# A change to a kernel

A Trainium2 kernel in Tile for eight cores. Each change is traced through the code before it is run; then its result is given, and at the end why.

## The inputs

From the reference program:

~~~python
D_MODEL = 1024
BATCH = 1
SEQ = 256
DEPTH = 1
N_MIXERS = 2
ATTN_HEADS = 8
HEAD_DIM = D_MODEL // ATTN_HEADS
MOBA_BLOCK = 256
MOBA_TOPK = 3
Q_CHUNK = 16
CONV_WIDTH = 3
FFN_HIDDEN = ((-(-8 * D_MODEL // 3) + 255) // 256) * 256
RMS_EPS = 1e-6
N_ATTN_LAYERS = (DEPTH + N_MIXERS - 1) // N_MIXERS
N_CONV_LAYERS = DEPTH // N_MIXERS
kernel_name = "moba_shortconv_hybrid_trunk"
_drawn_inputs = setup_float32
def setup_float32(seed: int = 0) -> dict:
    key = jax.random.key(0)
    ks = jax.random.split(key, 12)
    D, F = D_MODEL, FFN_HIDDEN
    na, nc = N_ATTN_LAYERS, N_CONV_LAYERS
    f32 = jnp.float32
    def w(k, shape, fan_in):
        return jax.random.normal(k, shape, f32) * (fan_in ** -0.5)
    def gain(k, shape):
        return 1.0 + 0.05 * jax.random.normal(k, shape, f32)
    return {
        "x": jax.random.normal(ks[0], (BATCH, SEQ, D), f32),
        "attn_norm": gain(ks[1], (na, D)),
        "attn_w_qkv": w(ks[2], (na, D, 3 * ATTN_HEADS * HEAD_DIM), D),
        "attn_w_o": w(ks[3], (na, ATTN_HEADS * HEAD_DIM, D), ATTN_HEADS * HEAD_DIM),
        "conv_norm": gain(ks[4], (nc, D)),
        "conv_w_in": w(ks[5], (nc, D, 3 * D), D),
        "conv_w": w(ks[6], (nc, CONV_WIDTH, D), CONV_WIDTH),
        "conv_w_out": w(ks[7], (nc, D, D), D),
        "ffn_norm": gain(ks[8], (DEPTH, D)),
        "ffn_w_in": w(ks[9], (DEPTH, D, 2 * F), D),
        "ffn_w_out": w(ks[10], (DEPTH, F, D), F),
        "final_norm": gain(ks[11], (D,)),
    }
def setup_float32(seed=0):
    import zlib
    import numpy as np
    out = dict(_drawn_inputs(seed))
    spreads = {}
    factors = {'attn_norm': 2.971, 'ffn_norm': 3.823}
    for name, (base, spread) in spreads.items():
        noise = np.random.default_rng([zlib.crc32(name.encode()), seed]).standard_normal(out[name].shape)
        drawn = base * np.exp(spread * noise) if base else spread * noise
        out[name] = __import__('jax').numpy.asarray(drawn.astype(out[name].dtype))
    for name, factor in factors.items():
        out[name] = (out[name] * factor).astype(out[name].dtype)
    return out
def setup_inputs():
    return {k: jnp.asarray(v).astype(jnp.bfloat16) for k, v in setup_float32(0).items()}
~~~

## The kernel

This version passes the check below.

~~~python
import concourse.bass as bass
import concourse.tile as tile
from concourse import mybir
BF = mybir.dt.bfloat16
F32 = mybir.dt.float32
I32 = mybir.dt.int32
AF = mybir.ActivationFunctionType
OP = mybir.AluOpType
AX = mybir.AxisListType
D = 1024
S = 256
NT = 2
FC = 352
EPS = 1e-6
SCALE = 128 ** -0.5
NEG = -1e30
MESH = ("core_a", "core_b", "hbm")
def input_shard_spec():
    return {
        "attn_w_o": (None, None, MESH),
        "ffn_w_out": (None, None, MESH),
        "final_norm": (MESH,),
    }
def kernel(tc, ins, outs):
    nc = tc.nc
    x = ins["x"]
    out = outs[0]
    pid = nc.sync.partition_id()
    with (
        tc.sbuf_pool(name="w", bufs=1) as wp,
        tc.sbuf_pool(name="act", bufs=1) as ap,
        tc.sbuf_pool(name="tmp", bufs=2) as tp,
        tc.psum_pool(name="ps", bufs=6) as pp,
        tc.psum_pool(name="pt", bufs=2) as pt,
    ):
        xs = [wp.tile([128, D], BF, name=f"x{h}") for h in range(NT)]
        for h in range(NT):
            (nc.sync if h == 0 else nc.scalar).dma_start(out=xs[h][:], in_=x[0, h * 128:(h + 1) * 128, :])
        ga = wp.tile([128, 8], BF, name="ga")
        gf = wp.tile([128, 8], BF, name="gf")
        with nc.allow_non_contiguous_dma(reason="norm gains"):
            nc.scalar.dma_start(out=ga[:], in_=ins["attn_norm"][0, :].rearrange("(k p) -> p k", p=128))
            nc.scalar.dma_start(out=gf[:], in_=ins["ffn_norm"][0, :].rearrange("(k p) -> p k", p=128))
        gfin = wp.tile([128, 128], BF, name="gfin")
        nc.scalar.dma_start(out=gfin[:], in_=ins["final_norm"][:].unsqueeze(0).to_broadcast([128, 128]))
        wq = wp.tile([128, 3, 8, 128], BF, name="wq")
        wqv = ins["attn_w_qkv"][0, :, :].rearrange("(k p) c -> p k c", p=128)
        for t in range(3):
            nc.sync.dma_start(out=wq[:, t, :, :], in_=wqv[:, :, bass.ds(pid * 128 + t * D, 128)])
        xo = wp.tile([128, NT, 128], BF, name="xo")
        nc.sync.dma_start(out=xo[:], in_=x[0, :, bass.ds(pid * 128, 128)].rearrange("(h p) c -> p h c", p=128))
        wo = wp.tile([128, 8, 128], BF, name="wo")
        nc.sync.dma_start(out=wo[:], in_=ins["attn_w_o"][0, :, :].rearrange("(k p) c -> p k c", p=128))
        wi = wp.tile([128, 8, 2, FC], BF, name="wi")
        wiv = ins["ffn_w_in"][0, :, :].rearrange("(k p) c -> p k c", p=128)
        for t in range(2):
            nc.sync.dma_start(out=wi[:, :, t, :], in_=wiv[:, :, bass.ds(pid * FC + t * 2816, FC)])
        wx = wp.tile([128, 3, 8, 128], BF, name="wx")
        wxv = ins["ffn_w_out"][0, :, :].rearrange("(r f) c -> f r c", r=8)
        for j in range(3):
            n = min(128, FC - j * 128)
            nc.sync.dma_start(out=wx[:n, j, :, :], in_=wxv[j * 128:j * 128 + n, :, :])
        ident = wp.tile([128, 128], BF, name="ident")
        nc.gpsimd.memset(ident[:], 1.0)
        nc.gpsimd.affine_select(out=ident[:], in_=ident[:], pattern=[[-1, 128]], compare_op=OP.is_equal, fill=0.0,
                                base=0, channel_multiplier=1)
        mask = wp.tile([128, 128], BF, name="mask")
        nc.gpsimd.memset(mask[:], 0.0)
        nc.gpsimd.affine_select(out=mask[:], in_=mask[:], pattern=[[-1, 128]], compare_op=OP.is_ge, fill=NEG,
                                base=0, channel_multiplier=1)
        ones = wp.tile([128, 1], BF, name="ones")
        nc.vector.memset(ones[:], 1.0)
        nhalf = wp.tile([128, 1], F32, name="nhalf")
        nc.vector.memset(nhalf[:], -0.5)
        warm = wp.tile([128, 1], F32, name="warm")
        nc.scalar.activation(warm[:], nhalf[:], AF.Exp)
        gff = wp.tile([128, 8], F32, name="gff")
        nc.vector.tensor_copy(gff[:], gf[:])
        def rstd_of(dst, ss):
            v = tp.tile([128, 1], F32, name="var")
            nc.gpsimd.tensor_scalar(v[:], ss, 1.0 / D, EPS, OP.mult, OP.add)
            nc.gpsimd.tensor_tensor(dst, v[:], nhalf[:], OP.pow)
        xT = wp.tile([128, 8, S], BF, name="xT")
        for h in range(NT):
            junk = tp.tile([128, D], BF, name="junk")
            ss = tp.tile([128, 1], F32, name="ss")
            if h == 0:
                nc.scalar.activation(junk[:], xs[h][:], AF.Square, accum_out=ss[:])
            else:
                nc.vector.tensor_tensor_reduce(junk[:], xs[h][:], xs[h][:], 1.0, 0.0, OP.mult, OP.add, ss[:])
            r = tp.tile([128, 1], F32, name="r")
            rstd_of(r[:], ss[:])
            xn = tp.tile([128, D], BF, name="xn")
            nc.vector.tensor_scalar(xn[:], xs[h][:], r[:], None, OP.mult)
            tps = pt.tile([128, 8, 128], BF, name="tps")
            for k in range(8):
                nc.tensor.transpose(tps[:, k, :], xn[:, k * 128:(k + 1) * 128], ident[:])
            nc.vector.tensor_tensor(xT[:, :, h * 128:(h + 1) * 128], tps[:], ga[:].unsqueeze(2).to_broadcast([128, 8, 128]),
                                    OP.mult)
        xoT = wp.tile([128, NT, 128], BF, name="xoT")
        tps = pt.tile([128, 8, 128], BF, name="tps")
        for h in range(NT):
            nc.tensor.transpose(tps[:, h, :], xo[:, h, :], ident[:])
        nc.scalar.copy(xoT[:], tps[:, 0:2, :])
        q = wp.tile([128, S], BF, name="q")
        kk = wp.tile([128, S], BF, name="kk")
        v = wp.tile([128, NT, 128], BF, name="v")
        for t, dst in ((0, q), (1, kk)):
            acc = pp.tile([128, 512], F32, name="acc")
            for k in range(8):
                nc.tensor.matmul(acc[:, 0:S], wq[:, t, k, :], xT[:, k, :], start=k == 0, stop=k == 7)
            if t == 0:
                nc.scalar.copy(dst[:], acc[:, 0:S])
            else:
                nc.vector.tensor_copy(dst[:], acc[:, 0:S])
        for h in range(NT):
            acc = pp.tile([128, 512], F32, name="acc")
            for k in range(8):
                nc.tensor.matmul(acc[:, 0:128], xT[:, k, h * 128:(h + 1) * 128], wq[:, 2, k, :], start=k == 0, stop=k == 7)
            nc.scalar.copy(v[:, h, :], acc[:, 0:128])
        atA = [wp.tile([128, 8, 128], BF, name=f"atA{h}") for h in range(NT)]
        x1A = [wp.tile([128, 8, 128], BF, name=f"x1A{h}") for h in range(NT)]
        stA = [wp.tile([128, 8, 1], F32, name=f"stA{h}") for h in range(NT)]
        acA = [wp.tile([128, 8, 384], BF, name=f"acA{h}") for h in range(NT)]
        fiA = [wp.tile([128, 8, 65], I32, name=f"fiA{h}") for h in range(NT)]
        shared = [t[:] for t in (*atA, *x1A, *stA, *acA, *fiA)]
        with tc.collective(replica_groups=[list(range(8))], shared_outs=shared, sems=10) as cc:
            sems = list(cc.sems)
            def bcast(dst, src):
                sem = sems.pop()
                inc = cc.remote_dma_broadcast_einops(dst, src, remote_sem=sem, repeat="R p f -> S p R f")
                cc.wait_inc(sem, inc, acquire=[dst])
            for h in range(NT):
                nk = (h + 1) * 128
                sps = pp.tile([128, 512], F32, name="acc")
                if h:
                    nc.tensor.matmul(sps[:, 0:128], q[:, 128:256], kk[:, 0:128], start=True, stop=True)
                nc.tensor.matmul(sps[:, nk - 128:nk], ident[:], mask[:], start=True, stop=False)
                nc.tensor.matmul(sps[:, nk - 128:nk], q[:, h * 128:(h + 1) * 128], kk[:, nk - 128:nk], start=False, stop=True)
                mx = tp.tile([128, 1], F32, name="mx")
                nc.vector.reduce_max(mx[:], sps[:, 0:nk], axis=AX.X)
                nc.vector.tensor_scalar(mx[:], mx[:], -SCALE, None, OP.mult)
                p = tp.tile([128, 256], BF, name="p")
                sm = tp.tile([128, 1], F32, name="sm")
                nc.scalar.activation(p[:, 0:nk], sps[:, 0:nk], AF.Exp, bias=mx[:], scale=SCALE, accum_out=sm[:])
                nc.vector.reciprocal(sm[:], sm[:])
                nc.vector.tensor_scalar(p[:, 0:nk], p[:, 0:nk], sm[:], None, OP.mult)
                tps = pt.tile([128, 8, 128], BF, name="tps")
                for j in range(h + 1):
                    nc.tensor.transpose(tps[:, j, :], p[:, j * 128:(j + 1) * 128], ident[:])
                pT = tp.tile([128, 2, 128], BF, name="pT")
                nc.vector.tensor_copy(pT[:, 0:h + 1, :], tps[:, 0:h + 1, :])
                acc = pp.tile([128, 512], F32, name="acc")
                for j in range(h + 1):
                    nc.tensor.matmul(acc[:, 0:128], v[:, j, :], pT[:, j, :], start=j == 0, stop=j == h)
                at = tp.tile([128, 128], BF, name="at")
                nc.vector.tensor_copy(at[:], acc[:, 0:128])
                bcast(atA[h][:], at[:])
            for k in range(8):
                nc.vector.tensor_scalar(wi[:, k, :, :], wi[:, k, :, :], gff[:, k:k + 1], None, OP.mult)
            x1b = [None] * NT
            for h in range(NT):
                acc = pp.tile([128, 512], F32, name="acc")
                for k in range(8):
                    nc.tensor.matmul(acc[:, 0:128], wo[:, k, :], atA[h][:, k, :], start=k == 0, stop=k == 7)
                b = tp.tile([128, 128], BF, name="x1b")
                x1b[h] = b
                nc.vector.tensor_tensor(b[:], acc[:, 0:128], xoT[:, h, :], OP.add)
                bcast(x1A[h][:], b[:])
                sq = tp.tile([128, 128], BF, name="sq")
                nc.scalar.activation(sq[:], b[:], AF.Square)
                sacc = pp.tile([128, 512], F32, name="acc")
                nc.tensor.matmul(sacc[:, 0:1], sq[:], ones[:], start=True, stop=True)
                st = tp.tile([128, 1], F32, name="st")
                nc.vector.tensor_copy(st[:], sacc[:, 0:1])
                bcast(stA[h][:], st[:])
            for h in range(NT):
                g = pp.tile([128, 512], F32, name="acc")
                u = pp.tile([128, 512], F32, name="acc")
                for k in range(8):
                    nc.tensor.matmul(g[:, 0:FC], x1A[h][:, k, :], wi[:, k, 0, :], start=k == 0, stop=k == 7)
                    nc.tensor.matmul(u[:, 0:FC], x1A[h][:, k, :], wi[:, k, 1, :], start=k == 0, stop=k == 7)
                ss = tp.tile([128, 1], F32, name="ss2")
                nc.vector.reduce_sum(ss[:], stA[h][:, :, 0], axis=AX.X)
                r = tp.tile([128, 1], F32, name="r2")
                rstd_of(r[:], ss[:])
                hr = tp.tile([128, 1], F32, name="hr")
                nc.vector.tensor_scalar(hr[:], r[:], 0.5, None, OP.mult)
                hr2 = tp.tile([128, 1], F32, name="hr2")
                nc.vector.tensor_tensor(hr2[:], hr[:], r[:], OP.mult)
                t = tp.tile([128, FC], F32, name="t")
                nc.scalar.activation(t[:], g[:, 0:FC], AF.Tanh, scale=hr[:])
                a = tp.tile([128, FC], F32, name="a")
                nc.vector.scalar_tensor_tensor(a[:], t[:], 1.0, g[:, 0:FC], OP.add, OP.mult)
                b = tp.tile([128, 384], BF, name="b")
                nc.vector.scalar_tensor_tensor(b[:, 0:FC], a[:], hr2[:], u[:, 0:FC], OP.mult, OP.mult)
                nc.vector.memset(b[:, FC:384], 0.0)
                tps = pt.tile([128, 8, 128], BF, name="tps")
                for j in range(3):
                    nc.tensor.transpose(tps[:, j, :], b[:, j * 128:(j + 1) * 128], ident[:])
                bT = tp.tile([128, 384], BF, name="bT")
                nc.vector.tensor_copy(bT[:], tps[:, 0:3, :].rearrange("p j t -> p (j t)"))
                bcast(acA[h][:], bT[:])
            for h in range(NT):
                acc = pp.tile([128, 512], F32, name="acc")
                nc.tensor.matmul(acc[:, 0:128], x1b[h][:], ident[:], start=True, stop=False)
                for j in range(3):
                    n = min(128, FC - j * 128)
                    for r in range(8):
                        nc.tensor.matmul(acc[:, 0:128], acA[h][:n, r, j * 128:(j + 1) * 128], wx[:n, j, r, :],
                                         start=False, stop=j == 2 and r == 7)
                fi = tp.tile([128, 65], I32, name="fi")
                junk2 = tp.tile([128, 128], BF, name="junk2")
                nc.scalar.activation(junk2[:], acc[:, 0:128], AF.Square, accum_out=fi[:, 64:65].bitcast(F32))
                nc.vector.tensor_tensor(fi[:, 0:64].bitcast(BF), acc[:, 0:128], gfin[:], OP.mult)
                bcast(fiA[h][:], fi[:])
            for h in range(NT):
                ss = tp.tile([128, 1], F32, name="ss3")
                nc.vector.reduce_sum(ss[:], fiA[h][:, :, 64:65].bitcast(F32).rearrange("p r o -> p (r o)"), axis=AX.X)
                r = tp.tile([128, 1], F32, name="r3")
                rstd_of(r[:], ss[:])
                o = tp.tile([128, 8, 128], BF, name="o")
                nc.vector.tensor_scalar(o[:], fiA[h][:, :, 0:64].bitcast(BF), r[:], None, OP.mult)
                nc.sync.dma_start(out=out[0, h * 128:(h + 1) * 128, :], in_=o[:].rearrange("p r c -> p (r c)"))
~~~

## The check

Each version is built for the chip and then run in the instruction-level simulator with its race detector on. The run must end, and the outputs must be finite and agree with the reference within bounds. A version can fail by a data race, a semaphore race, a deadlock, NaN or inf, wrong values, a read of memory that it has not written, or a refusal by the build. The simulator fills memory that was never written with NaN and refuses most reads of bytes that still belong to an earlier tile. Tile gives a tile its slot at its first write; tiles of one tag take their slots in the order in which the code first writes them, while other ready work may be reordered; a deadlock over slots is found when the kernel is built.

## Change 1, to the kernel above

~~~diff
--- before.py
+++ after.py
@@ -7,10 +7,12 @@
 AF = mybir.ActivationFunctionType
 OP = mybir.AluOpType
 AX = mybir.AxisListType
+ET = mybir.EngineType
 D = 1024
 S = 256
 NT = 2
 FC = 352
+FJ = ((0, 128), (128, 128), (256, 96))
 EPS = 1e-6
 SCALE = 128 ** -0.5
 NEG = -1e30
@@ -19,6 +21,7 @@
     return {
         "attn_w_o": (None, None, MESH),
         "ffn_w_out": (None, None, MESH),
+        "ffn_norm": (None, MESH),
         "final_norm": (MESH,),
     }
 def kernel(tc, ins, outs):
@@ -26,27 +29,34 @@
     x = ins["x"]
     out = outs[0]
     pid = nc.sync.partition_id()
+    def after(inst, other):
+        tc.add_manual_dep(inst.ins, other.ins.name,
+                          mybir.DependencyInfo(mybir.DependencyClass.Sync, mybir.DependencyReason.DATA), reason="pace")
     with (
         tc.sbuf_pool(name="w", bufs=1) as wp,
-        tc.sbuf_pool(name="act", bufs=1) as ap,
         tc.sbuf_pool(name="tmp", bufs=2) as tp,
-        tc.psum_pool(name="ps", bufs=6) as pp,
+        tc.psum_pool(name="ps", bufs=5) as pp,
         tc.psum_pool(name="pt", bufs=2) as pt,
+        tc.psum_pool(name="pw", bufs=1) as pw,
+        tc.manual_schedule(engines={ET.PE, ET.DVE, ET.Activation, ET.Pool, ET.SP}),
     ):
+        def acc_tile():
+            return pp.tile([128, 512], F32, name="acc")
+        def tps_tile():
+            return pt.tile([128, 8, 128], BF, name="tps")
         xs = [wp.tile([128, D], BF, name=f"x{h}") for h in range(NT)]
-        for h in range(NT):
-            (nc.sync if h == 0 else nc.scalar).dma_start(out=xs[h][:], in_=x[0, h * 128:(h + 1) * 128, :])
-        ga = wp.tile([128, 8], BF, name="ga")
-        gf = wp.tile([128, 8], BF, name="gf")
-        with nc.allow_non_contiguous_dma(reason="norm gains"):
-            nc.scalar.dma_start(out=ga[:], in_=ins["attn_norm"][0, :].rearrange("(k p) -> p k", p=128))
-            nc.scalar.dma_start(out=gf[:], in_=ins["ffn_norm"][0, :].rearrange("(k p) -> p k", p=128))
-        gfin = wp.tile([128, 128], BF, name="gfin")
-        nc.scalar.dma_start(out=gfin[:], in_=ins["final_norm"][:].unsqueeze(0).to_broadcast([128, 128]))
+        gn = wp.tile([8, 128], BF, name="gn")
+        gn2 = wp.tile([1, 128], BF, name="gn2")
+        nc.sync.dma_start(out=gn[:], in_=ins["attn_norm"][0, :].rearrange("(k p) -> k p", p=128))
+        nc.sync.dma_start(out=xs[0][:], in_=x[0, 0:128, :])
+        nc.sync.dma_start(out=xs[1][:], in_=x[0, 128:256, :])
         wq = wp.tile([128, 3, 8, 128], BF, name="wq")
         wqv = ins["attn_w_qkv"][0, :, :].rearrange("(k p) c -> p k c", p=128)
-        for t in range(3):
-            nc.sync.dma_start(out=wq[:, t, :, :], in_=wqv[:, :, bass.ds(pid * 128 + t * D, 128)])
+        for c in range(2):
+            for t in range(3):
+                nc.sync.dma_start(out=wq[:, t, c * 4:c * 4 + 4, :],
+                                  in_=wqv[:, c * 4:c * 4 + 4, bass.ds(pid * 128 + t * D, 128)])
+        nc.sync.dma_start(out=gn2[:], in_=ins["ffn_norm"][0:1, :])
         xo = wp.tile([128, NT, 128], BF, name="xo")
         nc.sync.dma_start(out=xo[:], in_=x[0, :, bass.ds(pid * 128, 128)].rearrange("(h p) c -> p h c", p=128))
         wo = wp.tile([128, 8, 128], BF, name="wo")
@@ -55,11 +65,24 @@
         wiv = ins["ffn_w_in"][0, :, :].rearrange("(k p) c -> p k c", p=128)
         for t in range(2):
             nc.sync.dma_start(out=wi[:, :, t, :], in_=wiv[:, :, bass.ds(pid * FC + t * 2816, FC)])
+        gfin = wp.tile([128, 128], BF, name="gfin")
+        nc.sync.dma_start(out=gfin[:], in_=ins["final_norm"][:].unsqueeze(0).to_broadcast([128, 128]))
         wx = wp.tile([128, 3, 8, 128], BF, name="wx")
         wxv = ins["ffn_w_out"][0, :, :].rearrange("(r f) c -> f r c", r=8)
-        for j in range(3):
-            n = min(128, FC - j * 128)
-            nc.sync.dma_start(out=wx[:n, j, :, :], in_=wxv[j * 128:j * 128 + n, :, :])
+        def load_wx(j, q, dep):
+            f0, n = FJ[j]
+            d = nc.sync.dma_start(out=wx[:n, j, q * 4:q * 4 + 4, :], in_=wxv[f0:f0 + n, q * 4:q * 4 + 4, :])
+            after(d, dep)
+        zer = wp.tile([128, 512], BF, name="zer")
+        nc.vector.memset(zer[:], 0.0)
+        ones = wp.tile([128, 1], BF, name="ones")
+        nc.vector.memset(ones[:], 1.0)
+        nhalf = wp.tile([128, 2], F32, name="nhalf")
+        nc.vector.memset(nhalf[:], -0.5)
+        epst = wp.tile([128, 1], F32, name="epst")
+        nc.vector.memset(epst[:], EPS)
+        warm = wp.tile([128, 1], F32, name="warm")
+        nc.scalar.activation(warm[:], epst[:], AF.Exp)
         ident = wp.tile([128, 128], BF, name="ident")
         nc.gpsimd.memset(ident[:], 1.0)
         nc.gpsimd.affine_select(out=ident[:], in_=ident[:], pattern=[[-1, 128]], compare_op=OP.is_equal, fill=0.0,
@@ -68,157 +91,194 @@
         nc.gpsimd.memset(mask[:], 0.0)
         nc.gpsimd.affine_select(out=mask[:], in_=mask[:], pattern=[[-1, 128]], compare_op=OP.is_ge, fill=NEG,
                                 base=0, channel_multiplier=1)
-        ones = wp.tile([128, 1], BF, name="ones")
-        nc.vector.memset(ones[:], 1.0)
-        nhalf = wp.tile([128, 1], F32, name="nhalf")
-        nc.vector.memset(nhalf[:], -0.5)
-        warm = wp.tile([128, 1], F32, name="warm")
-        nc.scalar.activation(warm[:], nhalf[:], AF.Exp)
-        gff = wp.tile([128, 8], F32, name="gff")
-        nc.vector.tensor_copy(gff[:], gf[:])
-        def rstd_of(dst, ss):
-            v = tp.tile([128, 1], F32, name="var")
-            nc.gpsimd.tensor_scalar(v[:], ss, 1.0 / D, EPS, OP.mult, OP.add)
-            nc.gpsimd.tensor_tensor(dst, v[:], nhalf[:], OP.pow)
+        identf = wp.tile([128, 128], F32, name="identf")
+        nc.gpsimd.tensor_copy(identf[:], ident[:])
+        wps = pw.tile([128, 512], F32, name="wps")
+        def spin(n, cols=512):
+            for _ in range(n):
+                nc.tensor.matmul(wps[:, 0:cols], zer[:, 0:128], zer[:, 0:cols], start=True, stop=True)
+        spin(8)
+        g9 = wp.tile([128, 9], F32, name="g9")
+        ss = wp.tile([128, 2], F32, name="ss")
         xT = wp.tile([128, 8, S], BF, name="xT")
+        tx = [None, None]
+        gps = tps_tile()
+        nc.tensor.transpose(gps[:, 0, 0:8], gn[:], ident[0:8, 0:8])
+        nc.vector.tensor_copy(g9[:, 0:8], gps[:, 0, 0:8])
         for h in range(NT):
+            tx[h] = tps_tile()
+            for k in range(8):
+                nc.tensor.transpose(tx[h][:, k, :], xs[h][:, k * 128:(k + 1) * 128], ident[:])
             junk = tp.tile([128, D], BF, name="junk")
-            ss = tp.tile([128, 1], F32, name="ss")
-            if h == 0:
-                nc.scalar.activation(junk[:], xs[h][:], AF.Square, accum_out=ss[:])
-            else:
-                nc.vector.tensor_tensor_reduce(junk[:], xs[h][:], xs[h][:], 1.0, 0.0, OP.mult, OP.add, ss[:])
-            r = tp.tile([128, 1], F32, name="r")
-            rstd_of(r[:], ss[:])
-            xn = tp.tile([128, D], BF, name="xn")
-            nc.vector.tensor_scalar(xn[:], xs[h][:], r[:], None, OP.mult)
-            tps = pt.tile([128, 8, 128], BF, name="tps")
-            for k in range(8):
-                nc.tensor.transpose(tps[:, k, :], xn[:, k * 128:(k + 1) * 128], ident[:])
-            nc.vector.tensor_tensor(xT[:, :, h * 128:(h + 1) * 128], tps[:], ga[:].unsqueeze(2).to_broadcast([128, 8, 128]),
-                                    OP.mult)
-        xoT = wp.tile([128, NT, 128], BF, name="xoT")
-        tps = pt.tile([128, 8, 128], BF, name="tps")
+            nc.scalar.activation(junk[:], xs[h][:], AF.Square, accum_out=ss[:, h:h + 1])
+            n = 8 if h == 0 else 6
+            nc.vector.tensor_tensor(xT[:, 0:n, h * 128:(h + 1) * 128], tx[h][:, 0:n, :],
+                                    g9[:, 0:n].unsqueeze(2).to_broadcast([128, n, 128]), OP.mult)
+            for k in range(n, 8):
+                nc.scalar.activation(xT[:, k, h * 128:(h + 1) * 128], tx[h][:, k, :], AF.Copy, scale=g9[:, k:k + 1])
+        r = wp.tile([128, 2], F32, name="r")
+        var = wp.tile([128, 2], F32, name="var")
+        nc.gpsimd.tensor_scalar(var[:], ss[:], 1.0 / D, EPS, OP.mult, OP.add)
+        nc.gpsimd.tensor_tensor(r[:], var[:], nhalf[:], OP.pow)
+        sr = wp.tile([128, 2], F32, name="sr")
+        nc.gpsimd.tensor_scalar(sr[:], r[:], SCALE, None, OP.mult)
+        nsr = wp.tile([128, 2], F32, name="nsr")
+        nc.gpsimd.tensor_scalar(nsr[:], r[:], -SCALE, None, OP.mult)
+        qa, ka = acc_tile(), acc_tile()
+        va = [acc_tile(), acc_tile()]
+        rb = wp.tile([128, S], F32, name="rb")
+        for c in range(2):
+            for t, dst in ((0, qa), (1, ka)):
+                for k in range(c * 4, c * 4 + 4):
+                    nc.tensor.matmul(dst[:, 0:S], wq[:, t, k, :], xT[:, k, :], start=k == 0, stop=k == 7)
+            for h in range(NT):
+                for k in range(c * 4, c * 4 + 4):
+                    nc.tensor.matmul(va[h][:, 0:128], xT[:, k, h * 128:(h + 1) * 128], wq[:, 2, k, :], start=k == 0, stop=k == 7)
+            if c == 0:
+                rps = acc_tile()
+                for h in range(NT):
+                    nc.tensor.matmul(rps[:, h * 128:(h + 1) * 128], r[:, h:h + 1].to_broadcast([128, 128]), identf[:],
+                                     start=True, stop=True)
+                nc.scalar.copy(rb[:], rps[:, 0:S])
+        q = wp.tile([128, S], F32, name="q")
+        kk = wp.tile([128, S], F32, name="kk")
+        v = wp.tile([128, NT, 128], BF, name="v")
+        nc.scalar.copy(q[:], qa[:, 0:S])
+        nc.vector.tensor_tensor(kk[:], ka[:, 0:S], rb[:], OP.mult)
         for h in range(NT):
-            nc.tensor.transpose(tps[:, h, :], xo[:, h, :], ident[:])
-        nc.scalar.copy(xoT[:], tps[:, 0:2, :])
-        q = wp.tile([128, S], BF, name="q")
-        kk = wp.tile([128, S], BF, name="kk")
-        v = wp.tile([128, NT, 128], BF, name="v")
-        for t, dst in ((0, q), (1, kk)):
-            acc = pp.tile([128, 512], F32, name="acc")
-            for k in range(8):
-                nc.tensor.matmul(acc[:, 0:S], wq[:, t, k, :], xT[:, k, :], start=k == 0, stop=k == 7)
-            if t == 0:
-                nc.scalar.copy(dst[:], acc[:, 0:S])
-            else:
-                nc.vector.tensor_copy(dst[:], acc[:, 0:S])
-        for h in range(NT):
-            acc = pp.tile([128, 512], F32, name="acc")
-            for k in range(8):
-                nc.tensor.matmul(acc[:, 0:128], xT[:, k, h * 128:(h + 1) * 128], wq[:, 2, k, :], start=k == 0, stop=k == 7)
-            nc.scalar.copy(v[:, h, :], acc[:, 0:128])
+            nc.scalar.activation(v[:, h, :], va[h][:, 0:128], AF.Copy, scale=r[:, h:h + 1])
         atA = [wp.tile([128, 8, 128], BF, name=f"atA{h}") for h in range(NT)]
         x1A = [wp.tile([128, 8, 128], BF, name=f"x1A{h}") for h in range(NT)]
         stA = [wp.tile([128, 8, 1], F32, name=f"stA{h}") for h in range(NT)]
-        acA = [wp.tile([128, 8, 384], BF, name=f"acA{h}") for h in range(NT)]
+        acA = [[wp.tile([n, 8, 128], BF, name=f"acA{h}{j}") for j, (_, n) in enumerate(FJ)] for h in range(NT)]
         fiA = [wp.tile([128, 8, 65], I32, name=f"fiA{h}") for h in range(NT)]
-        shared = [t[:] for t in (*atA, *x1A, *stA, *acA, *fiA)]
-        with tc.collective(replica_groups=[list(range(8))], shared_outs=shared, sems=10) as cc:
+        shared = [t[:] for t in (*atA, *x1A, *stA, *acA[0], *acA[1], *fiA)]
+        with tc.collective(replica_groups=[list(range(8))], shared_outs=shared, sems=14) as cc:
             sems = list(cc.sems)
             def bcast(dst, src):
                 sem = sems.pop()
                 inc = cc.remote_dma_broadcast_einops(dst, src, remote_sem=sem, repeat="R p f -> S p R f")
                 cc.wait_inc(sem, inc, acquire=[dst])
+                return cc.last_trigger
+            sps = [acc_tile(), acc_tile()]
+            p = [wp.tile([128, (h + 1) * 128], BF, name=f"p{h}") for h in range(NT)]
+            sm = [wp.tile([128, 1], F32, name=f"sm{h}") for h in range(NT)]
             for h in range(NT):
                 nk = (h + 1) * 128
-                sps = pp.tile([128, 512], F32, name="acc")
                 if h:
-                    nc.tensor.matmul(sps[:, 0:128], q[:, 128:256], kk[:, 0:128], start=True, stop=True)
-                nc.tensor.matmul(sps[:, nk - 128:nk], ident[:], mask[:], start=True, stop=False)
-                nc.tensor.matmul(sps[:, nk - 128:nk], q[:, h * 128:(h + 1) * 128], kk[:, nk - 128:nk], start=False, stop=True)
+                    nc.tensor.matmul(sps[h][:, 0:128], q[:, 128:256], kk[:, 0:128], start=True, stop=True)
+                nc.tensor.matmul(sps[h][:, nk - 128:nk], ident[:], mask[:], start=True, stop=False)
+                nc.tensor.matmul(sps[h][:, nk - 128:nk], q[:, h * 128:(h + 1) * 128], kk[:, nk - 128:nk], start=False, stop=True)
+            for h in range(NT):
+                nk = (h + 1) * 128
                 mx = tp.tile([128, 1], F32, name="mx")
-                nc.vector.reduce_max(mx[:], sps[:, 0:nk], axis=AX.X)
-                nc.vector.tensor_scalar(mx[:], mx[:], -SCALE, None, OP.mult)
-                p = tp.tile([128, 256], BF, name="p")
-                sm = tp.tile([128, 1], F32, name="sm")
-                nc.scalar.activation(p[:, 0:nk], sps[:, 0:nk], AF.Exp, bias=mx[:], scale=SCALE, accum_out=sm[:])
-                nc.vector.reciprocal(sm[:], sm[:])
-                nc.vector.tensor_scalar(p[:, 0:nk], p[:, 0:nk], sm[:], None, OP.mult)
-                tps = pt.tile([128, 8, 128], BF, name="tps")
+                nc.vector.reduce_max(mx[:], sps[h][:, 0:nk], axis=AX.X)
+                nmx = tp.tile([128, 1], F32, name="nmx")
+                nc.vector.tensor_tensor(nmx[:], mx[:], nsr[:, h:h + 1], OP.mult)
+                nc.scalar.activation(p[h][:], sps[h][:, 0:nk], AF.Exp, bias=nmx[:], scale=sr[:, h:h + 1], accum_out=sm[h][:])
+            at = [wp.tile([128, 128], BF, name=f"at{h}") for h in range(NT)]
+            trig = []
+            for h in range(NT):
+                nc.vector.reciprocal(sm[h][:], sm[h][:])
+                nc.vector.tensor_scalar(p[h][:], p[h][:], sm[h][:], None, OP.mult)
+            for h in range(NT):
+                tps = tps_tile()
                 for j in range(h + 1):
-                    nc.tensor.transpose(tps[:, j, :], p[:, j * 128:(j + 1) * 128], ident[:])
+                    nc.tensor.transpose(tps[:, j, :], p[h][:, j * 128:(j + 1) * 128], ident[:])
                 pT = tp.tile([128, 2, 128], BF, name="pT")
-                nc.vector.tensor_copy(pT[:, 0:h + 1, :], tps[:, 0:h + 1, :])
-                acc = pp.tile([128, 512], F32, name="acc")
+                (nc.vector.tensor_copy if h else nc.scalar.copy)(pT[:, 0:h + 1, :], tps[:, 0:h + 1, :])
+                acc = acc_tile()
                 for j in range(h + 1):
                     nc.tensor.matmul(acc[:, 0:128], v[:, j, :], pT[:, j, :], start=j == 0, stop=j == h)
-                at = tp.tile([128, 128], BF, name="at")
-                nc.vector.tensor_copy(at[:], acc[:, 0:128])
-                bcast(atA[h][:], at[:])
-            for k in range(8):
-                nc.vector.tensor_scalar(wi[:, k, :, :], wi[:, k, :, :], gff[:, k:k + 1], None, OP.mult)
+                (nc.vector.tensor_copy if h else nc.scalar.copy)(at[h][:], acc[:, 0:128])
+                trig.append(bcast(atA[h][:], at[h][:]))
+            for j in range(2):
+                load_wx(0, j, trig[1])
+            xoT = wp.tile([128, NT, 128], BF, name="xoT")
+            xoG = wp.tile([128, NT, 128], F32, name="xoG")
+            tps = tps_tile()
+            nc.tensor.transpose(tps[:, 2, 0:1], gn2[:], ident[0:1, 0:1])
+            for h in range(NT):
+                nc.tensor.transpose(tps[:, h, :], xo[:, h, :], ident[:])
+            nc.vector.tensor_copy(g9[:, 8:9], tps[:, 2, 0:1])
+            nc.vector.tensor_copy(xoT[:], tps[:, 0:2, :])
+            nc.vector.tensor_scalar(xoG[:], xoT[:], g9[:, 8:9], None, OP.mult)
+            spin(4)
             x1b = [None] * NT
             for h in range(NT):
-                acc = pp.tile([128, 512], F32, name="acc")
+                acc = acc_tile()
                 for k in range(8):
                     nc.tensor.matmul(acc[:, 0:128], wo[:, k, :], atA[h][:, k, :], start=k == 0, stop=k == 7)
-                b = tp.tile([128, 128], BF, name="x1b")
+                xg = wp.tile([128, 128], BF, name=f"xg{h}")
+                nc.vector.scalar_tensor_tensor(xg[:], acc[:, 0:128], g9[:, 8:9], xoG[:, h, :], OP.mult, OP.add)
+                tr = bcast(x1A[h][:], xg[:])
+                b = wp.tile([128, 128], BF, name=f"x1b{h}")
                 x1b[h] = b
                 nc.vector.tensor_tensor(b[:], acc[:, 0:128], xoT[:, h, :], OP.add)
-                bcast(x1A[h][:], b[:])
                 sq = tp.tile([128, 128], BF, name="sq")
                 nc.scalar.activation(sq[:], b[:], AF.Square)
-                sacc = pp.tile([128, 512], F32, name="acc")
+                sacc = acc_tile()
                 nc.tensor.matmul(sacc[:, 0:1], sq[:], ones[:], start=True, stop=True)
-                st = tp.tile([128, 1], F32, name="st")
-                nc.vector.tensor_copy(st[:], sacc[:, 0:1])
+                st = wp.tile([128, 1], F32, name=f"st{h}")
+                nc.scalar.copy(st[:], sacc[:, 0:1])
                 bcast(stA[h][:], st[:])
-            for h in range(NT):
-                g = pp.tile([128, 512], F32, name="acc")
-                u = pp.tile([128, 512], F32, name="acc")
-                for k in range(8):
-                    nc.tensor.matmul(g[:, 0:FC], x1A[h][:, k, :], wi[:, k, 0, :], start=k == 0, stop=k == 7)
-                    nc.tensor.matmul(u[:, 0:FC], x1A[h][:, k, :], wi[:, k, 1, :], start=k == 0, stop=k == 7)
-                ss = tp.tile([128, 1], F32, name="ss2")
-                nc.vector.reduce_sum(ss[:], stA[h][:, :, 0], axis=AX.X)
-                r = tp.tile([128, 1], F32, name="r2")
-                rstd_of(r[:], ss[:])
-                hr = tp.tile([128, 1], F32, name="hr")
-                nc.vector.tensor_scalar(hr[:], r[:], 0.5, None, OP.mult)
-                hr2 = tp.tile([128, 1], F32, name="hr2")
-                nc.vector.tensor_tensor(hr2[:], hr[:], r[:], OP.mult)
-                t = tp.tile([128, FC], F32, name="t")
-                nc.scalar.activation(t[:], g[:, 0:FC], AF.Tanh, scale=hr[:])
-                a = tp.tile([128, FC], F32, name="a")
-                nc.vector.scalar_tensor_tensor(a[:], t[:], 1.0, g[:, 0:FC], OP.add, OP.mult)
-                b = tp.tile([128, 384], BF, name="b")
-                nc.vector.scalar_tensor_tensor(b[:, 0:FC], a[:], hr2[:], u[:, 0:FC], OP.mult, OP.mult)
-                nc.vector.memset(b[:, FC:384], 0.0)
-                tps = pt.tile([128, 8, 128], BF, name="tps")
-                for j in range(3):
-                    nc.tensor.transpose(tps[:, j, :], b[:, j * 128:(j + 1) * 128], ident[:])
-                bT = tp.tile([128, 384], BF, name="bT")
-                nc.vector.tensor_copy(bT[:], tps[:, 0:3, :].rearrange("p j t -> p (j t)"))
-                bcast(acA[h][:], bT[:])
-            for h in range(NT):
-                acc = pp.tile([128, 512], F32, name="acc")
+            for j in range(1, 3):
+                for qq in range(2):
+                    load_wx(j, qq, tr)
+            spin(4)
+            hr = wp.tile([128, 2], F32, name="hr")
+            hr2 = wp.tile([128, 2], F32, name="hr2")
+            for h in range(NT):
+                s2 = tp.tile([128, 1], F32, name="s2")
+                nc.vector.reduce_sum(s2[:], stA[h][:, :, 0], axis=AX.X)
+                v2 = tp.tile([128, 1], F32, name="v2")
+                nc.gpsimd.tensor_scalar(v2[:], s2[:], 1.0 / D, EPS, OP.mult, OP.add)
+                r2 = tp.tile([128, 1], F32, name="r2")
+                nc.gpsimd.tensor_tensor(r2[:], v2[:], nhalf[:, 0:1], OP.pow)
+                nc.vector.tensor_scalar(hr[:, h:h + 1], r2[:], 0.5, None, OP.mult)
+                nc.vector.tensor_tensor(hr2[:, h:h + 1], hr[:, h:h + 1], r2[:], OP.mult)
+                pend = None
+                for j, (f0, n) in enumerate(FJ):
+                    gu = acc_tile()
+                    guv = gu[:, 0:2 * n].rearrange("p (t n) -> p t n", t=2)
+                    for k in range(8):
+                        nc.tensor.matmul(guv, x1A[h][:, k, :], wi[:, k, :, f0:f0 + n], start=k == 0, stop=k == 7)
+                    t = tp.tile([128, 128], F32, name="t")
+                    nc.scalar.activation(t[:, 0:n], gu[:, 0:n], AF.Tanh, scale=hr[:, h:h + 1])
+                    a = tp.tile([128, 128], F32, name="a")
+                    nc.vector.scalar_tensor_tensor(a[:, 0:n], t[:, 0:n], 1.0, gu[:, 0:n], OP.add, OP.mult)
+                    b = tp.tile([128, 128], BF, name="b")
+                    nc.vector.scalar_tensor_tensor(b[:, 0:n], a[:, 0:n], hr2[:, h:h + 1], gu[:, n:2 * n], OP.mult, OP.mult)
+                    def finish(h=h, j=j, n=n, b=b):
+                        tps = tps_tile()
+                        nc.tensor.transpose(tps[:n, 0, :], b[:, 0:n], ident[:])
+                        bT = wp.tile([n, 128], BF, name=f"bT{h}{j}")
+                        nc.scalar.copy(bT[:], tps[:n, 0, :])
+                        bcast(acA[h][j][:], bT[:])
+                    if pend:
+                        pend()
+                    pend = finish
+                pend()
+            nc.scalar.activation(warm[:], epst[:], AF.Sqrt)
+            for h in range(NT):
+                acc = acc_tile()
                 nc.tensor.matmul(acc[:, 0:128], x1b[h][:], ident[:], start=True, stop=False)
-                for j in range(3):
-                    n = min(128, FC - j * 128)
-                    for r in range(8):
-                        nc.tensor.matmul(acc[:, 0:128], acA[h][:n, r, j * 128:(j + 1) * 128], wx[:n, j, r, :],
-                                         start=False, stop=j == 2 and r == 7)
-                fi = tp.tile([128, 65], I32, name="fi")
+                for j, (f0, n) in enumerate(FJ):
+                    for rr in range(8):
+                        nc.tensor.matmul(acc[:, 0:128], acA[h][j][:, rr, :], wx[:n, j, rr, :],
+                                         start=False, stop=j == 2 and rr == 7)
+                fi = wp.tile([128, 65], I32, name=f"fi{h}")
                 junk2 = tp.tile([128, 128], BF, name="junk2")
                 nc.scalar.activation(junk2[:], acc[:, 0:128], AF.Square, accum_out=fi[:, 64:65].bitcast(F32))
                 nc.vector.tensor_tensor(fi[:, 0:64].bitcast(BF), acc[:, 0:128], gfin[:], OP.mult)
                 bcast(fiA[h][:], fi[:])
             for h in range(NT):
-                ss = tp.tile([128, 1], F32, name="ss3")
-                nc.vector.reduce_sum(ss[:], fiA[h][:, :, 64:65].bitcast(F32).rearrange("p r o -> p (r o)"), axis=AX.X)
-                r = tp.tile([128, 1], F32, name="r3")
-                rstd_of(r[:], ss[:])
+                s3 = tp.tile([128, 1], F32, name="s3")
+                nc.vector.reduce_sum(s3[:], fiA[h][:, :, 64:65].bitcast(F32).rearrange("p r o -> p (r o)"), axis=AX.X)
+                sd = tp.tile([128, 1], F32, name="sd")
+                nc.scalar.activation(sd[:], s3[:], AF.Sqrt, bias=epst[:], scale=1.0 / D)
+                r3 = tp.tile([128, 1], F32, name="r3")
+                nc.vector.reciprocal(r3[:], sd[:])
                 o = tp.tile([128, 8, 128], BF, name="o")
-                nc.vector.tensor_scalar(o[:], fiA[h][:, :, 0:64].bitcast(BF), r[:], None, OP.mult)
+                nc.vector.tensor_scalar(o[:], fiA[h][:, :, 0:64].bitcast(BF), r3[:], None, OP.mult)
                 nc.sync.dma_start(out=out[0, h * 128:(h + 1) * 128, :], in_=o[:].rearrange("p r c -> p (r c)"))
~~~

### Trace

1. The diff in order.
   - Constants: adds `ET` and `FJ`, and shards `ffn_norm` over `MESH`.
   - Pools: drops `act`, sets `ps` to 5 and adds `pw` 1. Manual schedule covers PE, DVE, Activation, Pool and SP.
   - Loads: everything moves to `nc.sync`. The gains arrive as `gn [8,128]` and `gn2 [1,128]`, `wq` in six pieces, and `wx` in six paced by `after`.
   - Constants in SBUF: `zer`, `nhalf [128,2]`, `epst`, `identf`. `spin` writes `wps`.
   - Norm 1: raw `xs` is transposed, `g9` applied, and `r` deferred into `rb`, `sr`, `nsr` and the `v` scale. `q` and `kk` become F32.
   - Collective: `acA` splits into six tiles, with `sems=14`. Attention loops are split.
   - FFN: the gain moves from `wi` into `xg`, with per-`j` `gu` tiles and a deferred `finish`.
   - End: Sqrt and reciprocal replace pow.

2. PSUM banks. `acc` is 512 x 4 = 2048 bytes and `tps` is 8 x 128 x 2 = 2048 bytes, one bank each. 5 + 2 + 1 = 8, the whole memory.

3. `acc` slots under a fixed order. First writes run `qa`, `ka`, `va[0]`, `va[1]`, `rps`, then `sps[0]`. The sixth needs one of these five free: the last reader of `rps` is `nc.scalar.copy(rb[:], rps[:, 0:S])`, written before. `sps[1]` needs another, such as that of `qa`, whose last reader is `nc.scalar.copy(q[:], qa[:, 0:S])`; its first matmul also reads `kk`, whose multiply needs `rb`, copied from `rps` during c=0. The next `acc` takes one of the others: `ka` is read by the `kk` multiply and `va[0]` by the Copy into `v`, both written earlier. No consumer stands behind the write it releases.

4. `tps` slots. `gps`, `tx[0]` and `tx[1]` share two. `tx[1]` needs `gps` released, and `nc.vector.tensor_copy(g9[:, 0:8], ...)` precedes. The xo tile and each `finish` tile likewise have their readers right after their writes.

5. Do the split accumulations survive? For c=0, k=0..3 opens `qa`, `ka`, `va[0]` and `va[1]`, each in its own bank. c=1 continues with k=4..7, `start` false, and no other start hits those banks. In `rps`, the second `start=True` clears bits over the bank; the Trainium skill's PSUM page says data stay, and each half is one complete matmul, so columns 0..127 hold.

6. Deferred norm values. `rps` is the broadcast r transposed against `identf`: out[m,n] = r[n]. So `kk` carries r of the key token. `sps` rows are query tokens, and exp uses `scale=sr[:, h:h+1]` = SCALE·r with bias −max·SCALE·r. The mask −1e30 times sr stays finite and gives exp 0. `v` rows are tokens scaled by `r`. This equals the old attention. `r` is finished on Pool before PE's reading matmul, a tracked tile dependency.

7. Operand legality. F32 pairs with F32 in `q`/`kk` and `r`/`identf`. The BF mask matmul only shares the F32 accumulator. Pool touches only SBUF, among it `ss`, `var`, `r`, `sr`, `nsr`, `identf`, `v2`, `r2`. `AF.Copy` takes an AP scale, which the ScalarE page allows as a per-partition pointer. The stationary `to_broadcast` is a zero step in the free dimension.

8. The one-column transpose `tps[:, 2, 0:1]`: does it damage anything? The PSUM page says an odd last slot is paired with zero, so byte 514 is zeroed. Row 2 starts at byte 512, and the xo transposes fill bytes 0..511. `g9[:, 8:9]` reads only the first slot. Whether a builder check dislikes a 2-byte output run is not decided by the printed lines.

9. Two engines on one bank: for h=1, DVE reads `tx[1][:, 0:6, :]` and ScalarE reads k=6,7 of the same bank. Tile tracks same-bank pairs of two engines within a tensor and orders them. `n = 8` for h=0 leaves `range(8, 8)` empty, and h=1 covers 6 + 2, so all of `xT` is written.

10. FFN gain. `acc` has own columns on partitions. `xg` = acc·g + xo·g, and `x1b` stays ungained for the residual and the `sq` statistics. The old `wi` scaling by `gff` is gone along with `gf`. `gn2` holds this core's 128 gains, sharded as `final_norm` is and matching the columns of `wo`. Consistent.

11. FFN loop by hand. j=0: n=128, `gu` 256 columns, gate 0..127, up 128..255. j=2: n=96, 192 columns from f0=256, ending at 352. Both views fit the bank. `hr2` = 0.5·r², giving silu(g·r)·u·r as before.

12. Does deferred `finish` read an overwritten `b`? `b` has two slots. b2 reuses b0's, whose transpose was issued by finish(0) in trip j=1. In the next h, b3 reuses b1's, transposed in trip j=2. Defaults `h=h, j=j, n=n, b=b` bind each trip, so the late call has the right tile.

13. Engine order for a cycle. PE: gu0, gu1, transpose0, gu2, transpose1, transpose2. ACT: tanh0, tanh1, copy0, tanh2, copy1, copy2. DVE: a0, b0, a1, b1 and so on. Each waits only on work written earlier. For h=1 the DVE sum needs `stA[1]`, broadcast before the FFN by every core. Written order satisfies all.

14. Semaphores: 2 attention, 2 x1, 2 statistics, 6 `acA`, 2 `fiA` = 14, equal to `sems=14`. One pop each, so no semaphore serves two broadcasts. Broadcast sources `at`, `xg`, `st`, `bT` and `fi` each have a bufs=1 name used once, so none is overwritten in flight.

15. `wx` coverage: `load_wx(0, 0)` and `(0, 1)`, then j=1,2 with two halves each, all six. For j=2 partitions 0..95 are written, and `wx[:n, j, rr, :]` reads 96. The dependency names an earlier trigger; nothing before that trigger needs `wx`. The body of `cc.last_trigger` is not printed.

16. `acA` for j=2 is [96,8,128] with source [96,128]; contraction is over 96, so the former zero padding is not needed. The end: sqrt(s3/D + EPS) then reciprocal equals the old pow. `epst` is set early. `wps` and `warm` are never read.

17. Weighing: no definite fault appears. The riskiest new access is the delayed read of `b` under two slots with a fixed order, closed by `if pend: pend()` before the next `b`. The remaining doubt is the builder's view of the one-element transpose, the 96-partition broadcast and the trigger dependency. The forecast is a pass.

Verdict before the run: it passes the check (chance of passing: 77 in 100).

### Result

The version passed the check.

## Why change 1 passed

A near version deadlocked:

~~~text
concourse.bass_interp.DeadlockException: Deadlock detected!
Tile gps_179 (needed by I-180, InstMatmult from kernel.py::111) is waiting for a slot of tag 'wps' of pool 'pw' (bufs=1); all of that tag's slots are held by wps_158.
If the tiles on a line above must be live at the same time, raise bufs= for their tag or give some of them another tag.
Core 0, ins I-181, InstTensorCopy from kernel.py::112 deadlocked waiting for instruction I-180, InstMatmult from kernel.py::111 to complete in instruction I-181
Core 0, ins I-184, InstTensorTensor from kernel.py::116 deadlocked waiting for instruction I-181, InstTensorCopy from kernel.py::112 to complete in instruction I-184
[cut]
~~~

From that version to this one:

~~~diff
--- before.py
+++ after.py
@@ -48,6 +48,6 @@
         gn = wp.tile([8, 128], BF, name="gn")
         gn2 = wp.tile([1, 128], BF, name="gn2")
+        nc.sync.dma_start(out=gn[:], in_=ins["attn_norm"][0, :].rearrange("(k p) -> k p", p=128))
         nc.sync.dma_start(out=xs[0][:], in_=x[0, 0:128, :])
-        nc.sync.dma_start(out=gn[:], in_=ins["attn_norm"][0, :].rearrange("(k p) -> k p", p=128))
         nc.sync.dma_start(out=xs[1][:], in_=x[0, 128:256, :])
         wq = wp.tile([128, 3, 8, 128], BF, name="wq")
@@ -103,12 +103,11 @@
         xT = wp.tile([128, 8, S], BF, name="xT")
         tx = [None, None]
+        gps = tps_tile()
+        nc.tensor.transpose(gps[:, 0, 0:8], gn[:], ident[0:8, 0:8])
+        nc.vector.tensor_copy(g9[:, 0:8], gps[:, 0, 0:8])
         for h in range(NT):
             tx[h] = tps_tile()
             for k in range(8):
                 nc.tensor.transpose(tx[h][:, k, :], xs[h][:, k * 128:(k + 1) * 128], ident[:])
-            if h == 0:
-                gps = pw.tile([128, 16], BF, name="gps", tag="wps")
-                nc.tensor.transpose(gps[:, 0:8], gn[:], ident[0:8, 0:8])
-                nc.vector.tensor_copy(g9[:, 0:8], gps[:, 0:8])
             junk = tp.tile([128, D], BF, name="junk")
             nc.scalar.activation(junk[:], xs[h][:], AF.Square, accum_out=ss[:, h:h + 1])
~~~

The tightest spot is the PSUM slot for `gps`. `spin(8)` opens `wps`, and `spin(4)` is called twice more inside the collective, before the `wo` matmuls and before the FFN, so the single `pw` slot stays held until the last of those matmuls.

The near version declared `gps = pw.tile([128, 16], BF, name="gps", tag="wps")`, asking that one slot for a second tile between the spins. Its message says so: `gps_179`, needed by I-180, waits for a slot of tag 'wps' (bufs=1), all held by wps_158. I-181, the `tensor_copy`, waits for I-180, and I-184 waits for I-181. The transpose into `gps` needs `wps` released, but the releasing spins come later in PE order under `tc.manual_schedule`. That closing edge is read from the code, since the message is cut.

The deciding rule, from the code and the message: a tile keeps its slot until its last access, so under this fixed PE order a one-slot tag cannot serve a second tile between two writes of the first.

Here `gps = tps_tile()` takes one of the two `tps` slots. `tx[0]` takes the other, and `tx[1]` needs `gps` released by `nc.vector.tensor_copy(g9[:, 0:8], gps[:, 0, 0:8])`, written before it. No later access holds `gps`. The near version yields no program, so nothing reaches a chip.

The trace in hindsight. The forecast was right. Step 4 decided this place: `gps` takes a `tps` slot, and its reader is written before `tx[1]` needs that slot. Step 2 counted the `pw` bank, but no step followed `wps` from `spin(8)` to the later `spin(4)` calls, and step 17 ranked `b` as the riskiest access instead. The recounts hold: 5 + 2 + 1 = 8 banks and 2 + 2 + 2 + 6 + 2 = 14 semaphores. The pass settles the doubts of steps 8, 15 and 17 for the build and simulator only: the one-column transpose, the 96-partition broadcast and the `cc.last_trigger` dependency. Step 15 rested on a body that is not printed.

To carry over. When a tile is given a one-slot tag under manual scheduling, find the last access of the tile already holding that slot; if it comes later in the same engine's fixed order than the new tile's first write, the slot never frees.
